# A change to a kernel

A Trainium2 kernel in raw Bass. Each change is traced through the code before it is run; then its result is given, and at the end why.

## The inputs

From the reference program:

~~~python
D_MODEL = 1024
BATCH = 1
SEQ = 256
DEPTH = 1
CHUNK = 64
RNN_WIDTH = 1024
RNN_BLOCKS = 16
RNN_BLOCK_DIM = RNN_WIDTH // RNN_BLOCKS
CONV_WIDTH = 4
LRU_C = 8.0
FOX_HEADS = 16
FOX_HEAD_DIM = 64
FOX_WIDTH = FOX_HEADS * FOX_HEAD_DIM
QUERY_BLOCK = 128
N_BRANCHES = 2
IN_COLS = 2 * RNN_WIDTH + 3 * FOX_WIDTH + FOX_HEADS + N_BRANCHES * D_MODEL
N_EXPERTS = 32
TOP_K = 4
D_FF = 1024
SWIGLU_LIMIT = 7.0
SWIGLU_ALPHA = 1.702
RMS_EPS = 1e-6
kernel_name = "hybrid_rglru_fox_moe_block"
_drawn_inputs = setup_inputs
def setup_inputs(seed: int = 0) -> dict:
    key = jax.random.key(seed)
    ks = jax.random.split(key, 24)
    f32 = jnp.float32
    nrm = lambda k, shape, scale: jax.random.normal(k, shape, f32) * scale
    u = jax.random.uniform(ks[9], (RNN_WIDTH,), f32, 0.9, 0.999)
    sig_l = u ** (1.0 / LRU_C)
    lru_lambda = jnp.log(sig_l) - jnp.log1p(-sig_l)
    return {
        "x": nrm(ks[0], (BATCH, SEQ, D_MODEL), 1.0),
        "g_mix": 1.0 + nrm(ks[1], (D_MODEL,), 0.02),
        "w_in": nrm(ks[2], (D_MODEL, IN_COLS), D_MODEL ** -0.5),
        "conv_w": nrm(ks[3], (CONV_WIDTH, RNN_WIDTH), CONV_WIDTH ** -0.5),
        "conv_b": nrm(ks[4], (RNN_WIDTH,), 0.01),
        "w_rg": nrm(ks[5], (RNN_BLOCKS, RNN_BLOCK_DIM, RNN_BLOCK_DIM), RNN_BLOCK_DIM ** -0.5),
        "b_rg": nrm(ks[6], (RNN_WIDTH,), 0.01),
        "w_ig": nrm(ks[7], (RNN_BLOCKS, RNN_BLOCK_DIM, RNN_BLOCK_DIM), RNN_BLOCK_DIM ** -0.5),
        "b_ig": nrm(ks[8], (RNN_WIDTH,), 0.01),
        "lru_lambda": lru_lambda,
        "b_f": 2.0 + nrm(ks[10], (FOX_HEADS,), 0.1),
        "w_lru_out": nrm(ks[11], (RNN_WIDTH, D_MODEL), RNN_WIDTH ** -0.5),
        "w_fox_out": nrm(ks[12], (FOX_WIDTH, D_MODEL), FOX_WIDTH ** -0.5),
        "w_o": nrm(ks[13], (D_MODEL, D_MODEL), D_MODEL ** -0.5),
        "g_ffn": 1.0 + nrm(ks[14], (D_MODEL,), 0.02),
        "w_router": nrm(ks[15], (D_MODEL, N_EXPERTS), D_MODEL ** -0.5),
        "b_router": nrm(ks[16], (N_EXPERTS,), 0.01),
        "w_gate_up": nrm(ks[17], (N_EXPERTS, D_MODEL, 2 * D_FF), D_MODEL ** -0.5),
        "b_gate_up": nrm(ks[18], (N_EXPERTS, 2 * D_FF), 0.01),
        "w_down": nrm(ks[19], (N_EXPERTS, D_FF, D_MODEL), D_FF ** -0.5),
        "b_down": nrm(ks[20], (N_EXPERTS, D_MODEL), 0.01),
        "g_final": 1.0 + nrm(ks[21], (D_MODEL,), 0.02),
    }
def setup_inputs(seed=0):
    import zlib
    import numpy as np
    out = dict(_drawn_inputs(seed))
    spreads = {}
    factors = {'b_rg': 26.616, 'b_ig': 25.74, 'b_gate_up': 8.0, 'b_down': 8.0, 'g_final': 20.972}
    for name, (base, spread) in spreads.items():
        noise = np.random.default_rng([zlib.crc32(name.encode()), seed]).standard_normal(out[name].shape)
        drawn = base * np.exp(spread * noise) if base else spread * noise
        out[name] = __import__('jax').numpy.asarray(drawn.astype(out[name].dtype))
    for name, factor in factors.items():
        out[name] = (out[name] * factor).astype(out[name].dtype)
    return out
~~~

## The kernel

This version passes the check below. Parts that the changes do not touch are left out, as marked.

~~~python
import math
from contextlib import ExitStack
import numpy as np
import concourse.bass as bass
from concourse import mybir
F32 = mybir.dt.float32
F32R = mybir.dt.float32r
I32 = mybir.dt.int32
ALU = mybir.AluOpType
ACT = mybir.ActivationFunctionType
AX = mybir.AxisListType
P = 128
S, D = 256, 1024
TT = S // P
KT = D // P
HEADS, HD = 16, 64
N_EXP, TOP_K, FF = 32, 4, 1024
CONV = 4
RMS_EPS = 1e-6
LRU_C = 8.0
LIMIT, ALPHA = 7.0, 1.702
MASKED = -1e30
BIG = 3.0e38
CC = 256
CHUNK = 2048
MIX_RING = 5
SLOTS = 64
ROUNDS = S // SLOTS
PAIRS = N_EXP // 2
GU_CHUNKS, DN_CHUNKS = KT, KT // 2
EXP_CHUNKS = GU_CHUNKS + DN_CHUNKS
ALL_CHUNKS = N_EXP * EXP_CHUNKS
C_LRU, C_K, C_Q, C_V, C_LG, C_GL, C_GF, C_WL, C_WF, C_WO = (4 * i for i in range(10))
MIX_CHUNKS = 40
W_IN_COL = {C_LRU: 0, C_K: 3072, C_Q: 2048, C_V: 4096, C_LG: 1024, C_GL: 5136, C_GF: 6160}
F_COL = 5120
assert MIX_CHUNKS % MIX_RING == 0
def together(e0):
    return [(e, c) for lo, hi in ((0, GU_CHUNKS), (GU_CHUNKS, EXP_CHUNKS)) for e in (e0, e0 + 1) for c in range(lo, hi)]
ORDER = together(0) + [(e, c) for e in range(2, N_EXP - 2) for c in range(EXP_CHUNKS)] + together(N_EXP - 2)
PLACE = {ec: q for q, ec in enumerate(ORDER)}
SCRATCH = 1024
N_PLACES = 24
PAIR_AT = [0, 2, 4, 6, 8, 10, 20, 22, 12, 14, 16, 18]
# ... lines 45 to 52 stand in the diff
    for turn, h in enumerate(range(N_PLACES + SINGLES, QUAD_FROM, 2)):
        loads.append((h, 2, PAIR_AT[(turn + SINGLES // 2) % len(PAIR_AT)]))
    for turn, h in enumerate(range(QUAD_FROM, ALL_CHUNKS, 4)):
        p = QUAD_AT[turn % len(QUAD_AT)]
        if h < QUAD_TO:
            loads.append((h, 4, p))
        elif h < ALL_CHUNKS - 2 * DN_CHUNKS:
            loads += [(h, 2, p), (h + 2, 2, p + 2)]
# ... lines 61 to 81 stand in the diff
                 w_lru_out, w_fox_out, w_o, g_ffn, w_router, b_router, w_gate_up, b_gate_up,
                 w_down, b_down, g_final, out):
    ctx = ExitStack()
    with ctx:
        def sb(name, shape, dt=F32):
            return ctx.enter_context(nc.sbuf_tensor(name, shape, dt))
        def bank(name):
            return ctx.enter_context(nc.psum_tensor(name, [P, 512], F32))
        def sem(name):
            return ctx.enter_context(nc.semaphore(name))
        def alias(name, shape, dt, at):
            return nc.alloc_sbuf_tensor_at(name, shape, dt, offset=at)
        BUF = 4 * CHUNK
        PADDED = 4 * KT * (S + CONV - 1)
        slab_bytes = 26 * BUF + PADDED
        sb("slab", [P, slab_bytes // 4])
        where = [nc.sbuf_base - slab_bytes]
        def take(n=BUF):
            at = where[0]
            where[0] += n
            return at
        def room(name, n):
            sb(name, [P, n // 4])
            return nc.sbuf_base - n
        in_order = ["spare", "spare2", "spare3", "spare4", "spare5", "spare6", "spare7", "lg", "k", "v", "q", "att", "xc", "mix2",
                    "mix3", "whi0", "r", "i", "whi1", "mix4", "mix0", "hl", "mix1", "lp"]
        place_at = [take(PADDED if n == "lp" else BUF) for n in in_order]
        at = dict(zip(in_order, place_at))
        mix_at = [at[f"mix{i}"] for i in range(MIX_RING)]
        mix = [alias(f"mix{i}", [P, CHUNK], F32, at) for i, at in enumerate(mix_at)]
        whi_at = [at[f"whi{i}"] for i in range(2)]
        w_hi = [alias(f"w_hi{i}", [P, KT, CC], F32R, at) for i, at in enumerate(whi_at)]
        w_lo = [alias(f"w_lo{i}", [P, KT, CC], F32R, at) for i, at in enumerate(mix_at)]
        k_at, lg_at, q_at, v_at, hl_at, xc_at, lp_at = (at[n] for n in ("k", "lg", "q", "v", "hl", "xc", "lp"))
        hh_at, x_at = take(), take()
        x_sb = alias("x_sb", [P, TT, D], F32, x_at)
        hT_hi = alias("hT_hi", [P, KT, S], F32R, hh_at)
# ... lines 119 to 137 left out
        bias = [alias(f"bias{i}", [P, 3 * P], F32, b) for i, b in enumerate((bias_at, probs_at + 2 * 4 * 2 * 3 * P))]
# ... lines 139 to 170 left out
        assert [place_at[p] for p in FIRST] == [at[n] for n in (
# ... lines 172 to 174 left out
        slot = [alias(f"slot{i}", [P, CHUNK], F32, p) for i, p in enumerate(place_at)]
        pairs = {i: alias(f"pair{i}", [P, 2 * CHUNK], F32, place_at[i]) for i in sorted({p for _, n, p in LOADS if n == 2})}
        quads = {i: alias(f"quad{i}", [P, 4 * CHUNK], F32, place_at[i]) for i in QUAD_AT}
        spill = 8
        yo = slot[YO_PLACE].rearrange("p (t d) -> p t d", t=TT)
        h2T_mid, h2T_tail = (alias(n, [P, 2, S], F32, gl_at + 4 * 512 * i) for i, n in enumerate(("h2T_mid", "h2T_tail")))
# ... lines 181 to 186 left out
        gfin_b = slot[GFIN_PLACE][:, 0:D]
        junk = [slot[GFIN_PLACE][:, D:2 * D], yo[:, 1, :]]
# ... lines 189 to 202 left out
        route_at = room("route", sum(4 * TT * w for _, w in widths))
        lg, rep, top8, msk, expw = (alias(n, [P, TT, w], F32, route_at + 4 * TT * sum(x for _, x in widths[:i]))
                                    for i, (n, w) in enumerate(widths))
# ... lines 206 to 215 left out
        ps, (pt, po) = ([both[:, 0:512], both[:, 512:1024]] for both in acc_pair)
        ga, gb = bank("ga"), bank("gb")
        ob = [po, ga]
        gate_banks = [ps, [ga, gb]]
        v_banks = [[pj[0], po], [pj[1], gb]]
        xT_bank = [ps[0], ps[1], pt, po]
        acc = [[ps[0], ps[1]], [pt, po]]
        out_banks = [[pt, po], pj]
        sig_first, sig = ps[0], pj[0]
        quarter_bank = [ga, gb, ps[0], ps[1]]
        pos_at = [bank[:, 256:256 + N_EXP] for bank in (ga, pj[1])]
        mix_loaded = [sem(f"mix{i}_loaded") for i in range(MIX_RING)]
        loaded = [sem(f"slot{i}_loaded") for i in range(N_PLACES)]
        x_loaded = [sem(f"x{t}_loaded") for t in range(TT)]
        rows_loaded, gatew_loaded, small_loaded, late_loaded = (
            sem(n) for n in ("rows_loaded", "gatew_loaded", "small_loaded", "late_loaded"))
# ... lines 232 to 255 left out
        sumsq2, sumsq2_ready, rms2, combT_psum, combT_ready, h2T_psum, h2T_ready, router_psum, neg_top, exp_top, mask_ready, pos_psum = (
            sem(n) for n in ("sumsq2", "sumsq2_ready", "rms2", "combT_psum", "combT_ready", "h2T_psum", "h2T_ready", "router_psum", "neg_top",
# ... lines 258 to 264 left out
        selw_transposed, selwt_ready, act_transposed, actT_ready, y_ready, scattered = (
            sem(n) for n in ("selw_transposed", "selwt_ready", "act_transposed", "actT_ready", "y_ready",
# ... lines 267 to 279 left out
                pair, half = divmod(c - g, 2)
                col = W_IN_COL[g] + pair * 2 * CC
                return w_in[half * D // 2:(half + 1) * D // 2, col:col + 2 * CC].rearrange("(k p) n -> p k n", p=P)
            if g == C_WO:
                half, pair = divmod(c - g, 2)
                return w_o[half * D // 2:(half + 1) * D // 2, pair * 2 * CC:(pair + 1) * 2 * CC].rearrange("(k p) n -> p k n", p=P)
            if g in W_IN_COL:
                w, col = w_in, W_IN_COL[g] + (c - g) * CC
            else:
                w, col = {C_WL: w_lru_out, C_WF: w_fox_out, C_WO: w_o}[g], (c - g) * CC
            return w[:, col:col + CC].rearrange("(k p) n -> p k n", p=P)
        @block.sync
        def _(sp):
            for t in range(TT):
                sp.dma_start(x_sb[:, t, :], x[0, t * P:(t + 1) * P, :]).then_inc(x_loaded[t], 16)
            def load_src(e, c, n):
                if c < GU_CHUNKS:
                    rows, i0 = w_gate_up[bass.ds(e, 1), c // 4 * 4 * P:(c // 4 + 1) * 4 * P, :], c % 4
                else:
                    j, i0 = divmod(c - GU_CHUNKS, 2)
                    rows = w_down[bass.ds(e, 1), 4 * j * P:4 * (j + 1) * P, :]
                return rows.rearrange("e (p i) n -> p (e i n)", i=4)[:, i0 * CHUNK:(i0 + n) * CHUNK]
            free_after = {mix_at[i]: (lambda c=MIX_CHUNKS - MIX_RING + i: sp.wait_ge(chunk_done, c + 1)) for i in range(MIX_RING)}
            for name in ("spare", "spare2", "spare3", "spare4", "spare5", "spare6", "spare7"):
                free_after[at[name]] = lambda: None
            free_after[lg_at] = lambda: sp.wait_ge(ylru_ready, 1)
            free_after[k_at] = lambda: sp.wait_ge(s_psum, HEADS)
            free_after[probs_at] = lambda: sp.wait_ge(o_psum, HEADS)
            free_after[v_at] = lambda: sp.wait_ge(o_psum, HEADS)
            free_after[q_at] = lambda: (sp.wait_ge(o_hi_ready, 2), sp.wait_ge(o_lo_ready, 2))
            free_after[hl_at] = lambda: sp.wait_ge(chunk_done, C_WF + 4)
            free_after[lp_at] = lambda: sp.wait_ge(merged_ready, 5)
            free_after[xc_at] = lambda: (sp.wait_ge(m_hi_ready, 5), sp.wait_ge(m_lo_ready, 5))
            free_after[whi_at[0]] = lambda: sp.wait_ge(chunk_done, MIX_CHUNKS - 1)
            def load_expert(load):
                h, n, p = LOADS[load]
                e, c = ORDER[h]
                if AFTER[load] < 0:
                    free_after[place_at[p]]()
# ... lines 319 to 329 stand in the diff
                sp.dma_start(bias[head % 2][:, :], decay_rows[head:head + 1, :].broadcast_to([P, 3 * P])).then_inc(bias_loaded[head % 2], 16)
            for c in range(MIX_CHUNKS):
                if c == 4:
                    sp.wait_ge(preset, 2)
                    sp.dma_start(wf[:, :, 0:HEADS], w_in[:, F_COL:F_COL + HEADS].rearrange("(k p) n -> p k n", p=P)).then_inc(small_loaded, 16)
                    sp.dma_start(bf[:, :], b_f.rearrange("(h a) -> h a", a=1)).then_inc(small_loaded, 16)
                    sp.dma_start(wr[:, :, :].rearrange("p (m i) n -> p m (i n)", i=4),
                                 w_router.rearrange("(m p i) n -> p m (i n)", p=P, i=4)).then_inc(small_loaded, 16)
                    sp.dma_start(brt[:, :], b_router.rearrange("(a n) -> a n", a=1).broadcast_to([P, N_EXP])).then_inc(small_loaded, 16)
                if c in EARLY:
                    load_expert(EARLY[c])
                if c >= MIX_RING:
                    sp.wait_ge(chunk_done, c - MIX_RING + 1)
                if c == 0:
                    for part, landed in enumerate((first_front, mix_loaded[0])):
                        ks = slice(part * KT // 2, (part + 1) * KT // 2)
                        sp.dma_start(mix[0].rearrange("p (k n) -> p k n", k=KT)[:, ks, :], mixer_chunk_src(0)[:, ks, :]).then_inc(landed, 16)
                    continue
                sp.dma_start(mix[c % MIX_RING].rearrange("p (k n) -> p k n", k=KT // 2 if c // 4 * 4 in (C_V, C_WO) else KT),
                             mixer_chunk_src(c)).then_inc(mix_loaded[c % MIX_RING], 16)
                if c == C_V + 3:
                    sp.wait_ge(cum_ready, 1)
                    sp.dma_start(decay_rows[:, 0:P], fz[:, 3, 0:P]).then_inc(decay_stored, 16)
                    sp.dma_start(decay_rows[:, P:], fz[:, 3, :]).then_inc(decay_stored, 16)
                    sp.wait_ge(decay_stored, 32)
                    load_bias(0)
                    load_bias(1)
                elif C_V + 5 <= c < C_V + 3 + HEADS:
                    load_bias(c - (C_V + 3))
                if c == 7:
                    for w, first in ((w_rg, 0), (w_ig, 1)):
                        heads = w.rearrange("(j two) i o -> two i j o", two=2)
                        for h in range(2):
                            o0 = HD * ((first + h) % 2)
                            sp.dma_start(gate_w[HD * h:HD * h + HD, :, o0:o0 + HD], heads[h]).then_inc(gatew_loaded, 16)
            load_expert(len(EARLY))
            sp.wait_ge(logits_ready, HEADS)
            for q in range(4):
                sp.dma_start(bgu[q * N_EXP:(q + 1) * N_EXP, :], b_gate_up[:, q * 512:(q + 1) * 512]).then_inc(late_loaded, 16)
            def load_halves(load, part):
                h, _, p = LOADS[load]
                cols = slice(part * CHUNK // 2, (part + 1) * CHUNK // 2)
                sp.dma_start(pairs[p][:, :].rearrange("p (c x) -> p c x", c=2)[:, :, cols],
                             load_src(*ORDER[h], 2).rearrange("p (c x) -> p c x", c=2)[:, :, cols]).then_inc(loaded[p], 16)
            for load in range(len(EARLY) + 1, BY_HALVES[0]):
                if place_at[LOADS[load][2]] == at["mix2"]:
                    sp.wait_ge(chunk_done, C_WO + 2)
                    load_halves(BY_HALVES[0], 0)
                load_expert(load)
            sp.wait_ge(half_chunk, 3)
            load_halves(BY_HALVES[2], 0)
            sp.wait_ge(chunk_done, MIX_CHUNKS)
            load_halves(BY_HALVES[0], 1)
            load_halves(BY_HALVES[2], 1)
            for load in range(BY_HALVES[-1] + 1, len(LOADS) - 1):
                if load == BDN_LOAD:
                    sp.wait_ge(selw_ready, 1)
                    for g in range(4):
                        sp.dma_start(bdn[g * N_EXP:(g + 1) * N_EXP, :], b_down[:, g * CC:(g + 1) * CC]).then_inc(late_loaded, 16)
                load_expert(load)
            h, _, p = LOADS[-1]
            sp.wait_ge(chunk_done, MIX_CHUNKS + AFTER[-1] + 1)
            for part, landed in enumerate((loaded[p], end_loaded)):
                cols = slice(part * CHUNK // 2, (part + 1) * CHUNK // 2)
                sp.dma_start(slot[p][:, cols], load_src(*ORDER[h], 1)[:, cols]).then_inc(landed, 16)
# ... lines 395 to 398 left out
            with sp.If(over > 0):
                sp.wait_ge(chunk_done, MIX_CHUNKS + ALL_CHUNKS)
                with sp.Fori(1, ROUNDS) as r:
                    with sp.Fori(0, N_EXP) as e:
                        for c in range(EXP_CHUNKS):
                            sp.wait_ge(chunk_done, r * ALL_CHUNKS + e * EXP_CHUNKS + (MIX_CHUNKS + c - EXP_CHUNKS + 1))
                            sp.dma_start(slot[spill + c][:, :], load_src(e, c, 1)).then_inc(loaded[spill + c], 16)
            sp.end_ifs()
            for n, (t, h) in enumerate(((0, 0), (0, 1), (1, 0))):
# ... lines 408 to 412 left out
        def _(g):
# ... lines 414 to 442 left out
            g.tensor_tensor(w_lo[0][:, KT // 2:, :], mix[0][:, CHUNK // 2:].rearrange("p (k n) -> p k n", k=KT // 2),
# ... lines 444 to 457 left out
        def _(act):
# ... lines 459 to 524 left out
            for part, ready in enumerate((second_hi_front, hi_ready)):
# ... lines 526 to 540 left out
            for c in range(KT):
# ... lines 542 to 555 left out
                for j in (c, c + 1):
                    act.wait_ge(gates_psum, j + 1)
                    for gates, b_at, first in ((R, V_BRG, 0), (I, V_BIG, 1)):
                        for h in range(2):
                            o0, rows_h = HD * ((first + h) % 2), slice(HD * h, HD * h + HD)
# ... lines 561 to 564 left out
            for s in range(HEADS + 2):
# ... lines 566 to 574 left out
                if s < HEADS:
                    act.wait_ge(logits_ready, s + 1)
                    for q, (lo, hi) in enumerate(((0, P), (P, 3 * P))):
# ... lines 578 to 659 left out
            def sigmoid_of(n, to=sig):
                act.wait_ge(gate_ready, n + 1)
                act.activation(to[:, :], gate, ACT.Sigmoid, scale=ALPHA).then_inc(sig_ready, 1)
            def actT_copy(n, to=actT, src=pj[0]):
                act.wait_ge(act_transposed, n + 1)
                act.activation(to, src[:, :].rearrange("p (j h s) -> p j h s", h=2, s=SLOTS), ACT.Identity).then_inc(actT_ready, 1)
            def selWT_copy(p, src=pj[1]):
                act.wait_ge(selw_transposed, p + 1)
                act.activation(selWT, src[:, :].rearrange("p (i n) -> p i n", i=2), ACT.Identity).then_inc(selwt_ready, 1)
            def Y_copy(n, chunks=None):
                act.wait_ge(chunk_done, n * EXP_CHUNKS + (MIX_CHUNKS + EXP_CHUNKS) if chunks is None else chunks)
# ... lines 671 to 690 left out
            for n in range(2, N_EXP - 1):
# ... lines 692 to 702 left out
                if n == COMB_AT:
                    act.wait_ge(combT_psum, 1)
                    act.activation(combT, pj[1][:, 0:S], ACT.Identity).then_inc(combT_ready, 1)
# ... lines 706 to 713 left out
            with act.If(over > 0):
                with act.Fori(1, ROUNDS) as r:
                    with act.Fori(0, PAIRS) as p:
# ... lines 717 to 727 left out
            act.end_ifs()
# ... lines 729 to 747 left out
        def _(dve):
# ... lines 749 to 803 left out
            def taps(c, first, last):
                dve.wait_ge(tap_ready, 2 * c + 2)
                for i in range(first, last + 1):
# ... lines 807 to 875 left out
            for s in range(HEADS + 2):
                if 1 <= s <= HEADS:
# ... lines 878 to 880 left out
                    for q, (lo, hi) in enumerate(((0, P), (P, 3 * P))):
# ... lines 882 to 888 left out
                if s < HEADS:
                    dve.wait_ge(bias_masked, s + 1)
                    dve.wait_ge(s_psum, s + 1)
                    link(v.tensor_tensor(L[:, s % 2, :], ps[s % 2][:, 0:3 * P], bias[s % 2][:, :], ALU.add))
# ... lines 893 to 960 left out
            def build_onehot(p):
                v.tensor_copy(onehot[:, :, :].rearrange("p (i h) s -> p i h s", i=2),
                              half_pick[:, bass.ds(p * 2, 2), :].unsqueeze(3).broadcast_to([P, 2, 2, SLOTS])).then_inc(onehot_ready, 1)
# ... lines 964 to 967 left out
            def add_residual(pair, t):
                return v.tensor_tensor(strips(pair, t).rearrange("q i n -> q n i"),
                                       x_sb[:, t, pair * 512:(pair + 1) * 512].rearrange("q (n i) -> q n i", i=4),
                                       out_banks[pair][t][:, :].rearrange("q (n i) -> q n i", i=4), ALU.add)
            dve.wait_ge(chunk_done, C_WO + 3)
            for t in range(TT):
                add_residual(0, t).then_inc(dve_evac, 1)
            def add_last(t):
                add_residual(1, t).then_inc(x2_last, 1)
# ... lines 977 to 1039 left out
            def build_sel_at(p, marks):
                v.tensor_tensor(sel, iota[:, :, :].unsqueeze(1).broadcast_to([P, TT, 2, SLOTS]),
                                pos[:, :, bass.ds(p * 2, 2)].unsqueeze(3).broadcast_to([P, TT, 2, SLOTS]),
# ... lines 1043 to 1046 left out
            def weigh_sel_at(p, marks):
                wide = [P, 2, 2, SLOTS]
                halves = [selW[:, t, :, :].rearrange("p i (u s) -> p i u s", u=2) for t in range(TT)]
                for t in range(TT):
                    v.tensor_tensor(halves[t], iota[:, :, :].unsqueeze(1).broadcast_to(wide),
                                    pos[:, t, bass.ds(p * 2, 2)].unsqueeze(2).unsqueeze(3).broadcast_to(wide),
                                    ALU.is_equal).then_inc(marked, 1)
                dve.wait_ge(marked, marks + 3)
                for t in range(TT):
                    ins = v.tensor_tensor(halves[t], halves[t],
                                          comb[:, t, bass.ds(p * 2, 2)].unsqueeze(2).unsqueeze(3).broadcast_to(wide), ALU.mult)
# ... lines 1058 to 1063 left out
            def glu_of(n, chunks=None, sig=sig):
                dve.wait_ge(chunk_done, n * EXP_CHUNKS + (MIX_CHUNKS + GU_CHUNKS) if chunks is None else chunks)
# ... lines 1066 to 1095 left out
            for n in range(N_EXP):
# ... lines 1097 to 1101 left out
                if n % 2 and p < PAIRS:
# ... lines 1103 to 1107 left out
                    dve.wait_ge(chunk_done, n * EXP_CHUNKS + (MIX_CHUNKS + GU_CHUNKS + 1))
# ... lines 1109 to 1114 left out
            with dve.If(over > 0):
                with dve.Fori(1, ROUNDS) as r:
# ... lines 1117 to 1119 left out
                    with dve.Fori(0, PAIRS) as p:
# ... lines 1121 to 1123 left out
                        dve.wait_ge(chunk_done, n * EXP_CHUNKS + MIX_CHUNKS)
# ... lines 1125 to 1131 left out
            dve.end_ifs()
# ... lines 1133 to 1156 left out
        def _(pe):
            mm = nc.tensor.matmul
            pe.wait_ge(ident_ready, 1)
            def stay_awake(count, to=pj[1]):
                for _ in range(count):
                    mm(to[:, 0:P], ident[:, :], ident[:, :], start=True, stop=True)
            stay_awake(8)
            pe.wait_ge(norm_loaded, 16)
            nc.tensor.transpose(gb[:, 0:KT], rows[V_GMIX:V_GMIX + KT, :], ident[0:KT, 0:KT]).then_inc(vec_psum, 1)
            stay_awake(8)
# ... lines 1167 to 1186 left out
            def v_chunk(c):
# ... lines 1188 to 1196 left out
                for t in range(TT):
                    for m in range(KT // 2):
# ... lines 1199 to 1201 left out
                        for n, (w, x_) in enumerate(((w_hi[b], hT_hi), (w_hi[b], hT_lo), (w_lo[r], hT_hi))):
# ... lines 1203 to 1206 left out
            def chunk(c):
# ... lines 1208 to 1213 left out
                for a, k in [(a, k) for a in range(2) for k in range(KT)]:
                    if a == 0 and k == KT // 2:
                        pe.wait_ge(lo_back_ready, c)
                    for n, (w, x_) in enumerate(((w_hi[b], a_hi), (w_hi[b], a_lo), (w_lo[r], a_hi))):
                        to = gb[:, 0:S] if c == C_WF + 3 and a else pj[b][:, a * S:(a + 1) * S]
                        last = mm(to, w[:, k, a * P:(a + 1) * P], x_[:, k, :], start=(k == 0 and n == 0), stop=(k == KT - 1 and n == 2))
# ... lines 1220 to 1222 left out
            def out_slice(c, t, m):
                half, pair = divmod(c - C_WO, 2)
                k, b, r = half * KT // 2 + m, c % 2, c % MIX_RING
                for n, (w, x_) in enumerate(((w_hi[b], y_hi), (w_hi[b], y_lo), (w_lo[r], y_hi))):
# ... lines 1227 to 1247 left out
            def first_chunk():
                front, rear = range(0, KT // 2), range(KT // 2, KT)
                def product(w, x_, k, first=False, end=False):
                    for a in range(2):
                        last = mm((pj[0], gb)[a][:, 0:S], w[0][:, k, a * P:(a + 1) * P], x_[:, k, :], start=first, stop=end)
# ... lines 1253 to 1256 left out
                for k in front:
                    if k % 2 == 0:
                        if k:
                            stay_awake(1, pj[1])
                        pe.wait_ge(hT_hi_ready, k // 2 + 1)
                    product(w_hi, hT_hi, k, first=(k == 0))
# ... lines 1263 to 1314 left out
            for s in range(HEADS + 2):
                if s < HEADS and s % 2 == 0:
# ... lines 1317 to 1323 left out
                    for q, (c0, n) in enumerate(((0, P), (P, 2 * P))):
                        for h in range(2):
                            r0 = HD * h
                            last = mm(ps[h][:, c0:c0 + n], Q[r0:r0 + HD, j, q * P:(q + 1) * P], K[r0:r0 + HD, j, 0:n],
# ... lines 1328 to 1369 left out
                        last = nc.tensor.transpose(acc[c // 2][c % 2][:, j * S + t * P:j * S + (t + 1) * P],
                                                   x2[:, t, (2 * c + j) * P:(2 * c + j + 1) * P], ident[:, :])
                last.then_inc(h2T_psum, 1)
            def route(c, t):
                for k in (2 * c, 2 * c + 1):
                    last = mm((ga, gb)[t][:, 0:N_EXP], h2T_at(k)[:, t * P:(t + 1) * P], wr[:, k, :], start=(k == 0),
                              stop=(k == KT - 1))
                return last
            def last_chunk():
                pe.wait_ge(hi_ready, MIX_CHUNKS - 1)
                pe.wait_ge(lo_front_ready, MIX_CHUNKS)
                for t in range(TT):
                    for m in range(KT // 2):
                        if t == 0 and m == KT // 4:
                            pe.wait_ge(lo_back_ready, MIX_CHUNKS - 1)
                        if t == 1 and m == 0:
                            x2_transpose(0)
                            x2_transpose(1)
                        if t == 1 and m == 1:
                            x2_transpose(2, (0,))
                            x2_transpose(3, (0,))
                        if t == 1 and m == KT // 2 - 1:
                            pe.wait_ge(h2T_ready, 2)
                            route(0, 0)
                            route(1, 0)
                            pe.wait_ge(h2T_ready, 3)
                            route(2, 0)
                            pe.wait_ge(h2T_last, 1)
                            route(3, 0).then_inc(router_psum, 1)
                        last = out_slice(MIX_CHUNKS - 1, t, m)
                        if m == (KT // 2 - 1, KT // 4 - 1)[t]:
                            last.then_inc(half_chunk, 1)
                last.then_inc(chunk_done, 1)
            for c in range(3):
                out_chunk(C_WO + c)
            pe.wait_ge(wr_ready, 1)
            pe.wait_ge(ri_ready, 4 * KT)
# ... lines 1407 to 1412 stand in the diff
            pe.wait_ge(mask_ready, 1)
            mm(pos_at[0], tri, msk[:, 0, :], start=True, stop=True).then_inc(pos_psum, 1)
            mm(pos_at[1], ones, msk[:, 0, :], start=True, stop=False)
            pe.wait_ge(h2T_ready, 4)
            route(2, 1)
            pe.wait_ge(h2T_last, 2)
            route(3, 1).then_inc(router_psum, 1)
            def transpose_max():
                pe.wait_ge(maxp_ready, 1)
                nc.tensor.transpose(po[0:1, 0:P], stat[:, 36:37], ident[:, :]).then_inc(maxT_psum, 1)
            def add_residual(t, h):
                mm(acc[t][h][:, :], ident[:, :], as_read(x2)[:, t, h, :, :].rearrange("q i n -> q n i"), start=False, stop=True,
                   skip_group_check=True)
            def gather_half(b):
                for k in range(b * KT // 2, (b + 1) * KT // 2):
                    for t in range(TT):
                        last = mm((ga, gb)[b][:, k % 4 * P:(k % 4 + 1) * P], x2[:, t, k * P:(k + 1) * P], sel[:, t, :, :],
                                  start=(t == 0), stop=(t == TT - 1))
                last.then_inc(gathered, 1)
            def gate_up_bias(i, start=True):
                for b in range(2):
                    half = slice(b * 2 * N_EXP, (b + 1) * 2 * N_EXP)
                    mm(pj[b][:, :], onehot[half, 2 * i:2 * i + 2, :].rearrange("p h s -> p (h s)"), bgu[half, :], start=start,
                       stop=False, skip_group_check=not start)
            def gate_up(i, chunk_at, first=False, rear=None, between=None):
                if not first:
                    gate_up_bias(i)
                for c in range(GU_CHUNKS):
                    w = chunk_at(c)
                    if between:
                        between(c)
                    if first and c == 3:
                        gather_tile(2, 1)
                        gather_tile(3, 1)
                    if first and c % 4 < 2:
                        pe.wait_ge(first_by_act, c // 2 + c % 2 + 1)
                    elif first and c % 2 == 0:
                        pe.wait_ge(first_by_dve, c // 4 + 1)
                    if first and c == 2:
                        pe.wait_ge(late_loaded, 64)
# ... lines 1453 to 1456 left out
                    for q in range(4):
                        h = SLOTS * (q % 2)
                        last = mm(pj[q // 2][h:h + SLOTS, :], hg[:, c, i, :], w[:, q * 512:(q + 1) * 512],
                                  start=(first and c == 0), stop=(c == GU_CHUNKS - 1), skip_group_check=first)
                    last.then_inc(chunk_done, 1)
            def transpose_selW(to=pj[1]):
                for i in range(2):
                    for t in range(TT):
                        last = nc.tensor.transpose(to[:, (i * TT + t) * P:(i * TT + t + 1) * P], selW[:, t, i, :], ident[:, :])
                last.then_inc(selw_transposed, 1)
            def transpose_act(to=pj[0]):
                for j in range(4):
                    last = nc.tensor.transpose(to[:, j * P:(j + 1) * P],
                                               up.rearrange("p (r i) -> p i r", i=4)[:, j, :], ident[:, :])
                last.then_inc(act_transposed, 1)
            def transpose_comb():
                for t in range(TT):
                    for g in range(4):
                        last = mm(pj[1][g * N_EXP:(g + 1) * N_EXP, t * P:(t + 1) * P], comb[:, t, :], ident[:, :], start=True, stop=True)
                last.then_inc(combT_psum, 1)
            def add_down_bias():
                for step in range(2):
                    for t, g in ((0, step), (0, step + 2), (1, 1 - step), (1, 3 - step)):
                        rows_g = slice(g * N_EXP, (g + 1) * N_EXP)
                        mm(acc[t][g // 2][:, g % 2 * CC:(g % 2 + 1) * CC], combT[rows_g, t * P:(t + 1) * P], bdn[rows_g, :],
                           start=False, stop=True, skip_group_check=True).then_inc(combT_psum, 1)
                    pe.wait_ge(combT_psum, 5 + 4 * step)
            def down(i, chunk_at, actT=actT, to=gb, which=range(DN_CHUNKS), second_half=None):
                for c in which:
                    w = chunk_at(GU_CHUNKS + c)
                    for a in range(2):
                        f = 2 * c + a
                        if second_half and f == KT - 1:
                            second_half()
                        for q in range(2):
                            h = SLOTS * q
                            last = mm(to[h:h + SLOTS, :], actT[:, f % 4, f // 4, :],
                                      w[:, a * D + q * 512:a * D + (q + 1) * 512], start=(f == 0), stop=(f == KT - 1))
                    last.then_inc(chunk_done, 1)
            def scatter(i, t, first=False, Y=Y, signal=None):
                for q in range(2):
                    h = SLOTS * q
                    last = mm(acc[t][q][:, :], selWT[h:h + SLOTS, i, t * P:(t + 1) * P], Y[h:h + SLOTS, :],
                              start=first, stop=True, skip_group_check=True)
# ... lines 1501 to 1519 left out
            def chunk_of(n, c):
                h = PLACE[n, c]
                load = LOAD_OF[h]
                if h == LOADS[load][0] and load not in BY_HALVES[1::2]:
                    pe.wait_ge(loaded[PLACE_OF[h]], 16 * COUNT[load])
                first, n_halves, p = LOADS[load]
                if load in BY_HALVES:
                    side = (load - BY_HALVES[0]) % 2
                    return pairs[p - side][:, bass.ts(side, CHUNK)]
                return {1: slot, 2: pairs, 4: quads}[n_halves][p][:, bass.ts(h - first, CHUNK)]
# ... lines 1530 to 1537 left out
            gate_up(0, lambda c: chunk_of(0, c), first=True)
# ... lines 1539 to 1543 left out
            gate_up(1, lambda c: chunk_of(1, c), between=early_transposes)
            pe.wait_ge(actT_ready, 1)
            down(0, lambda c: chunk_of(0, c), actT_first)
            pe.wait_ge(act_ready, 2)
            transpose_act()
            pe.wait_ge(y_ready, 1)
            gather_half(1)
            pe.wait_ge(selwt_ready, 1)
            for t in range(TT):
                scatter(0, t, True)
            pe.wait_ge(actT_ready, 2)
            pe.wait_ge(hgb_ready, 1)
            down(1, lambda c: chunk_of(1, c))
            def up_to_act(p, i, n, chunk_at, last=False):
                if i == 0:
                    pe.wait_ge(hga_ready, p)
                    pe.wait_ge(onehot_ready, p + 1)
                else:
                    pe.wait_ge(selwt_ready, p + 1)
                gate_up(i, chunk_at, rear=p if i == 0 else None)
                if not last:
                    if i == 0:
                        pe.wait_ge(sel_ready, p + 2)
                    else:
                        pe.wait_ge(y_ready, n)
                    gather_half(i)
                if i == 0:
                    pe.wait_ge(selw_ready, p + 1)
                    pe.wait_ge(up_ready, n + 1)
                    transpose_selW(ga if last else pj[1])
                pe.wait_ge(y_ready, n)
                scatter(1 - i, 0)
                pe.wait_ge(act_ready, n + 1)
                transpose_act(gb if last else pj[0])
                scatter(1 - i, 1)
            def before_down(p, i, n):
                pe.wait_ge(actT_ready, n + 1)
# ... lines 1581 to 1620 stand in the diff
            pe.wait_ge(selwt_ready, PAIRS)
            down(0, lambda c: chunk_of(N_EXP - 2, c), actT_late, which=range(0, 2))
            pe.wait_ge(act_ready, N_EXP)
            transpose_act()
            down(0, lambda c: chunk_of(N_EXP - 2, c), actT_late, which=range(2, 4))
            pe.wait_ge(actT_ready, N_EXP)
            down(1, lambda c: chunk_of(N_EXP - 1, c), to=ga, which=range(0, 1))
            pe.wait_ge(y_ready, N_EXP - 1)
            scatter(0, 0)
            down(1, lambda c: chunk_of(N_EXP - 1, c), to=ga, which=range(1, DN_CHUNKS), second_half=lambda: pe.wait_ge(end_loaded, 16))
            scatter(0, 1)
            over = pe.value_load(flag_i[0:1, 0:1], min_val=0, max_val=1)
            pe.wait_ge(y_ready, N_EXP)
            for t in range(TT):
                scatter(1, t, Y=Y_last, signal=bank_done)
            with pe.If(over > 0):
                with pe.Fori(1, ROUNDS) as r:
                    with pe.Fori(0, PAIRS) as p:
                        pair = r * PAIRS + p
                        pe.wait_ge(sel_ready, pair + 1)
                        gather_half(0)
                        gather_half(1)
                        pe.wait_ge(hga_ready, pair)
                        pe.wait_ge(hgb_ready, pair)
                        pe.wait_ge(onehot_ready, pair + 1)
                        for i in range(2):
                            n = r * N_EXP + p * 2 + i
                            def chunk_at(c):
                                pe.wait_ge(loaded[spill + c], n * 16 + 16 * (TOTAL[spill + c] - N_EXP + 1))
                                return slot[spill + c][:, :]
                            gate_up(i, chunk_at)
                            pe.wait_ge(act_ready, n + 1)
                            if i == 0:
                                pe.wait_ge(selw_ready, pair + 1)
                                transpose_selW()
                            transpose_act()
                            pe.wait_ge(actT_ready, n + 1)
                            pe.wait_ge(selwt_ready, pair + 1)
                            down(i, chunk_at)
# ... lines 1660 to 1662 left out
            pe.end_ifs()
_INS = ["x", "g_mix", "w_in", "conv_w", "conv_b", "w_rg", "b_rg", "w_ig", "b_ig", "lru_lambda", "b_f", "w_lru_out",
        "w_fox_out", "w_o", "g_ffn", "w_router", "b_router", "w_gate_up", "b_gate_up", "w_down", "b_down", "g_final"]
def kernel(**inputs):
# ... lines 1667 to 1670 left out
    for name in _INS:
        a = np.ascontiguousarray(inputs[name])
        arrays[f"in_{name}"] = a
        args.append(nc.dram_tensor(f"in_{name}", a.shape, mybir.dt.from_np(a.dtype), kind="ExternalInput").ap())
# ... lines 1675 to 1678 left out
~~~

## The check

Each version is built for the chip and then run in the instruction-level simulator with its race detector on. The run must end, and the outputs must be finite and agree with the reference within bounds. A version can fail by a data race, a semaphore race, a deadlock, NaN or inf, wrong values, a read of memory that it has not written, or a refusal by the build. The simulator fills memory that was never written with NaN and refuses most reads of bytes that still belong to an earlier tile.

## Change 1, to the kernel above

~~~diff
--- before.py
+++ after.py
@@ -45,8 +45,7 @@
 SINGLES = 12
 QUAD_AT = [0, 4, 8, 20, 12, 16]
 FIRST = [p + i for p in PAIR_AT for i in range(2)]
-COMB_AT = 8
-RESIDUAL_AT = 6
+COMB_AT = 14
 QUAD_FROM, QUAD_TO = EXP_CHUNKS * 8, EXP_CHUNKS * (N_EXP - 4)
 def plan():
     loads = [(h, 1, FIRST[h % N_PLACES]) for h in range(N_PLACES + SINGLES)]
@@ -61,21 +60,26 @@
         else:
             loads += [(h + m, 1, p + m) for m in range(4)]
     return loads
-LOOPED = range(QUAD_FROM // (2 * EXP_CHUNKS) + 1, QUAD_TO // (2 * EXP_CHUNKS))
+LOOPED = range(1, 14)
+IN_TURNS = range(2 * EXP_CHUNKS * LOOPED[0], 2 * EXP_CHUNKS * (LOOPED[-1] + 1))
 LOADS = plan()
 BY_HALVES = range(N_PLACES - 4, N_PLACES)
-AFTER, COUNT, LOAD_OF, PLACE_OF, TOTAL = [], [], {}, {}, [0] * N_PLACES
+AFTER, COUNT, SIGNAL, LOAD_OF, PLACE_OF, TOTAL = [], [], [], {}, {}, [0] * N_PLACES
 _last = {}
 for _i, (_h, _n, _p) in enumerate(LOADS):
     AFTER.append(max((_last.get(_p + _m, -1) for _m in range(_n))))
-    TOTAL[_p] += 1 if _i not in BY_HALVES else 2 * (_i in BY_HALVES[::2])
-    COUNT.append(TOTAL[_p])
+    if _h in IN_TURNS:
+        SIGNAL.append((QUAD_AT[(_h - IN_TURNS[0]) // 4 % len(QUAD_AT)], _n))
+    else:
+        SIGNAL.append((_p, 1 if _i not in BY_HALVES else 2 * (_i in BY_HALVES[::2])))
+    TOTAL[SIGNAL[-1][0]] += SIGNAL[-1][1]
+    COUNT.append(TOTAL[SIGNAL[-1][0]])
     for _m in range(_n):
         _last[_p + _m] = _h + _m
         LOAD_OF[_h + _m], PLACE_OF[_h + _m] = _i, _p + _m
 EARLY = {12: 0, 14: 1, 16: 2, 18: 3, 20: 4, 22: 5, 24: 6, 29: 7, 33: 8, 36: 9, 37: 10, 38: 11}
 GFIN_PLACE, YO_PLACE = 0, 4
-BDN_LOAD = next(i for i, (h, _, _) in enumerate(LOADS) if h >= 6 * EXP_CHUNKS)
+BDN_LOAD = next(i for i, (h, _, _) in enumerate(LOADS) if h >= 11 * EXP_CHUNKS)
 NVEC = 72
 V_GMIX, V_CONVW, V_CONVB, V_BRG, V_BIG, V_LAM, V_GFFN = 0, 8, 40, 48, 56, 64, 72
 def hybrid_block(nc, x, g_mix, w_in, conv_w, conv_b, w_rg, b_rg, w_ig, b_ig, lru_lambda, b_f,
@@ -319,11 +323,12 @@
                 else:
                     sp.wait_ge(chunk_done, MIX_CHUNKS + AFTER[load] + 1)
                 to = {1: slot, 2: pairs, 4: quads}[n][p]
+                s, units = SIGNAL[load]
                 if n < 4 or c < GU_CHUNKS:
-                    sp.dma_start(to[:, :], load_src(e, c, n)).then_inc(loaded[p], 16)
+                    sp.dma_start(to[:, :], load_src(e, c, n)).then_inc(loaded[s], 16 * units)
                 else:
                     sp.dma_start(to[:, :].rearrange("p (m x) -> p m x", m=2),
-                                 w_down[bass.ds(e, 1), :, :].rearrange("e (m p i) n -> p (e m) (i n)", m=2, p=P)).then_inc(loaded[p], 16)
+                                 w_down[bass.ds(e, 1), :, :].rearrange("e (m p i) n -> p (e m) (i n)", m=2, p=P)).then_inc(loaded[s], 16 * units)
             def load_bias(head):
                 if head >= 2:
                     sp.wait_ge(logits_ready, head - 1)
@@ -1407,6 +1412,7 @@
             last_chunk()
             route(0, 1)
             route(1, 1)
+            stay_awake(2, ps[0])
             x2_transpose(2, (1,))
             x2_transpose(3, (1,))
             pe.wait_ge(prefix_ready, 2)
@@ -1581,40 +1587,41 @@
                 if i == 1:
                     pe.wait_ge(hgb_ready, p + 1)
             def chunk_in_turn(p, i, c):
-                h = 2 * EXP_CHUNKS * LOOPED[0] + i * EXP_CHUNKS + c
-                load = LOAD_OF[h]
-                for turn, at_p in enumerate(LOOPED):
-                    there = LOAD_OF[h + 2 * EXP_CHUNKS * turn]
-                    assert LOADS[there][1:] == LOADS[load][1:] and COUNT[there] == COUNT[load] + turn
-                    assert PLACE[2 * at_p + i, c] == h + 2 * EXP_CHUNKS * turn
-                first, n_halves, place = LOADS[load]
-                if h == first:
-                    pe.wait_ge(loaded[place], p * 16 + 16 * (COUNT[load] - LOOPED[0]))
-                return {2: pairs, 4: quads}[n_halves][place][:, bass.ts(h - first, CHUNK)]
-            for n in [*range(2, 2 * LOOPED[0]), *range(2 * LOOPED[-1] + 2, N_EXP - 2)]:
+                h = IN_TURNS[0] + i * EXP_CHUNKS + c
+                place = QUAD_AT[h // 4 % len(QUAD_AT)]
+                last = h // 4 * 4 + 3
+                units = COUNT[LOAD_OF[last]]
+                for at_p in LOOPED:
+                    turn = 2 * EXP_CHUNKS * (at_p - LOOPED[0])
+                    assert PLACE[2 * at_p + i, c] == h + turn and PLACE_OF[h + turn] == place + h % 4
+                    assert SIGNAL[LOAD_OF[last + turn]][0] == place and COUNT[LOAD_OF[last + turn]] == units + 4 * (at_p - LOOPED[0])
+                if h % 4 == 0:
+                    pe.wait_ge(loaded[place], p * 64 + 16 * (units - 4 * LOOPED[0]))
+                return quads[place][:, bass.ts(h % 4, CHUNK)]
+            with pe.Fori(LOOPED[0], LOOPED[-1] + 1) as turn:
+                for one in range(2):
+                    def chunk_at(c):
+                        return chunk_in_turn(turn, one, c)
+                    up_to_act(turn, one, turn * 2 + one, chunk_at)
+                    before_down(turn, one, turn * 2 + one)
+                    if one == 0:
+                        with pe.If(turn == COMB_AT // 2):
+                            transpose_comb()
+                            pe.wait_ge(late_loaded, 128)
+                            pe.wait_ge(combT_ready, 1)
+                            add_down_bias()
+                            for t in range(TT):
+                                for h in range(2):
+                                    add_residual(t, h)
+                        pe.end_ifs()
+                    down(one, chunk_at)
+            for n in range(2 * LOOPED[-1] + 2, N_EXP - 2):
                 p, i = divmod(n, 2)
-                if n == 2 * LOOPED[-1] + 2:
-                    with pe.Fori(LOOPED[0], LOOPED[-1] + 1) as turn:
-                        for one in range(2):
-                            def chunk_at(c):
-                                return chunk_in_turn(turn, one, c)
-                            up_to_act(turn, one, turn * 2 + one, chunk_at)
-                            before_down(turn, one, turn * 2 + one)
-                            down(one, chunk_at)
                 def chunk_at(c):
                     return chunk_of(n, c)
                 up_to_act(p, i, n, chunk_at)
                 before_down(p, i, n)
-                if n == COMB_AT:
-                    pe.wait_ge(selwt_ready, p + 1)
-                    transpose_comb()
                 down(i, chunk_at)
-                if n == COMB_AT:
-                    pe.wait_ge(late_loaded, 128)
-                    pe.wait_ge(combT_ready, 1)
-                    add_down_bias()
-                if RESIDUAL_AT <= n < RESIDUAL_AT + 2 * TT:
-                    add_residual((n - RESIDUAL_AT) // 2, n % 2)
             up_to_act(PAIRS - 1, 0, N_EXP - 2, lambda c: chunk_of(N_EXP - 2, c), last=True)
             gate_up(1, lambda c: chunk_of(N_EXP - 1, c))
             pe.wait_ge(actT_ready, N_EXP - 1)
~~~

### Trace

1. The diff, in order.
   - Constants: `COMB_AT` goes from 8 to 14. `RESIDUAL_AT` goes.
   - Plan: `LOOPED` becomes turns 1..13. `IN_TURNS` is chunks 24..335. `SIGNAL` gives each load a semaphore and a unit count. `BDN_LOAD` moves to h >= 132.
   - Sync queue: expert loads increment `loaded[s]` by `16 * units`.
   - PE after `route(1, 1)`: `stay_awake(2, ps[0])` is added.
   - PE main loop: experts 2..27 run in one `Fori`, `chunk_in_turn` waits once per four chunks, and the combine block sits under `pe.If(turn == COMB_AT // 2)` before `down`. The block's former `pe.wait_ge(selwt_ready, p + 1)` is gone, and `add_residual` moves into it.

2. Do the places line up for `quads[place]`? Chunk 24 is a single at `FIRST[0] = 0`, and `QUAD_AT[6 % 6] = 0`. Chunks 28 and 32 sit at 4 and 8. Chunk 36 is the first pair, `PAIR_AT[6] = 20`, and `QUAD_AT[3] = 20`. Chunks 40 and 44 give 12 and 16. Chunk 96 is the first quad, at place 0, with 18 % 6 = 0. The cycle is 24 chunks, so turn 13 (312..335) also matches. Places are consecutive `BUF` takes, so four slots form one quad. Closed.

3. Are the counts right? Place 0: chunk 0 gives 1 unit, chunks 24..27 give four, so `units` is 5. At turn 1 the wait is 64 + 16*(5 - 4) = 80 = 16*5. At turn 7 it is 448 + 16 = 464 = 16*29. At turn 13 it is 832 + 16 = 848 = 16*53. Place 16 starts with 2 units from the halves load 20, then two pairs at 44 and 46 give 6; the wait at turn 1 is 64 + 32 = 96. Singles, pairs and quads all add four units per turn, so the asserts hold.

4. Several DMAs now share one semaphore. Can a partial sum meet a wait? The Trainium skill's DMA page warns that two in flight on one semaphore can fill each other's count. Here the PE waits only for the sum of the whole group, and the next group on that place waits for `MIX_CHUNKS + AFTER[load] + 1`, which follows the PE's wait. At turn 1, loads 24..27 must all land for 80, and chunk 120's lap cannot have started. Closed.

5. Can waiting for the whole group hang? Chunk 27's load needs chunk 3 done, and chunk 47's needs chunk 23. Both precede the PE's wait. Chunks from 336 signal their own place with one unit, matching `chunk_of`, which uses `PLACE_OF[h]` and `COUNT[load]`. The overflow waits use `TOTAL`, which was accumulated on the same semaphores. Closed.

6. `bdn`: `late_loaded` gets 64 from `bgu` and 64 from `bdn`. The second set is issued just before load 132, whose predecessors need chunks near 107. The PE's wait for 128 comes at expert 14, chunk 168 onward. It is met.

7. `stay_awake(2, ps[0])` writes `ps[0][:, 0:128]`, which held the x2 transpose of c = 0. `last_chunk` already waited for `h2T_ready` 2, and `route(0, 0)` and `route(0, 1)` read the copied result, so the bank has been evacuated. The next use of the bank, as gather, is a later PE write. No conflict shows.

8. The accumulators in the combine block: `combT_psum` is 1 after the transposes, then `add_down_bias` waits for 5 and 9. Step 0 writes `acc[0][0]`, `acc[0][1]`, `acc[1][0]` and `acc[1][1]` from row groups 0, 2, 1 and 3. Step 1 starts only after 5, so no bank gets two row tiles at once. `add_residual` follows 9 with K = 128 and `start=False`. The block runs once, at turn 7, so fixed thresholds suit it.

9. `transpose_comb` writes `pj[1]` from column 0 to 255. What was in `pj[1]`? In `up_to_act(7, 0, 14)`, `transpose_selW(ga if last else pj[1])` fills `pj[1]` with all four blocks, 512 columns. `selWT_copy(7)` on ScalarE reads the whole bank and then increments `selwt_ready` to 8. Between that and `transpose_comb` the PE issues `scatter(1, 0)`, waits for `act_ready` 15, issues `transpose_act` and `scatter(1, 1)`, and then `before_down` waits for `actT_ready` 15. For i = 0 there is nothing else in `before_down`.

10. Does `actT_ready` 15 imply that `selWT_copy(7)` has read `pj[1]`? `actT_copy` reads `pj[0]` and has its own semaphore. It would cover the other copy only if ScalarE issues `selWT_copy` first. The lines holding that order are left out. The printed evidence: `scatter(1, 1)` for the previous pair reads `selWT` after `transpose_act`, so the new `selWT` may only be written after that scatter, while the activation transpose is available earlier. That favours `actT_copy` first. `up_to_act` for i = 1 also waits for `selwt_ready, p + 1` before `gate_up` overwrites `pj[1]`, although `before_down` has already waited for `actT_ready` of the same pair. That wait would be idle if `actT_ready` covered it. The overflow code and the tail likewise wait for both.

11. So at turn 7 the PE can issue `transpose_comb` into `pj[1]` while ScalarE still has `selWT_copy(7)` to run. The old code closed this with `pe.wait_ge(selwt_ready, p + 1)` directly before the transposes. The Trainium skill's PSUM page says TensorE writing and ScalarE reading one bank and quadrant together is a collision. The same overlap would also replace part of the transposed selection with `comb`.

12. Could the combine block hang? The PE now waits for `combT_ready` before `down(0)` of expert 14. ScalarE must reach the `COMB_AT` copy without needing expert 14's down chunks. A `Y_copy(14)` ahead of it would block, but its place is not printed, so this stays only possible.

13. Weighing: the load semaphores, places, counts and accumulator order hold. The fault standing on printed lines is the unguarded reuse of `pj[1]`, and the hang depends on unseen order. The forecast is a data race on that bank at turn 7; it would pass only if the hidden ScalarE order puts `selWT_copy` before `actT_copy`.

Verdict before the run: it fails with a data race (chance of passing: 27 in 100).

### Result

The version read memory that it had not written, or went out of bounds.

~~~text
RuntimeError: Attempt to read data for sbuf tensor quad0_119 (id: 91) accessed memory that's potentially conflicting with
  - slot0_83 (line 97, 
~~~

## Why change 1 failed

Another version passed the same check. Against the failing version:

~~~diff
--- before.py
+++ after.py
@@ -322,12 +322,15 @@
                     free_after[place_at[p]]()
                 else:
                     sp.wait_ge(chunk_done, MIX_CHUNKS + AFTER[load] + 1)
-                to = {1: slot, 2: pairs, 4: quads}[n][p]
                 s, units = SIGNAL[load]
+                if h in IN_TURNS:
+                    to = quads[p - h % 4][:, h % 4 * CHUNK:(h % 4 + n) * CHUNK]
+                else:
+                    to = {1: slot, 2: pairs, 4: quads}[n][p][:, :]
                 if n < 4 or c < GU_CHUNKS:
-                    sp.dma_start(to[:, :], load_src(e, c, n)).then_inc(loaded[s], 16 * units)
+                    sp.dma_start(to, load_src(e, c, n)).then_inc(loaded[s], 16 * units)
                 else:
-                    sp.dma_start(to[:, :].rearrange("p (m x) -> p m x", m=2),
+                    sp.dma_start(to.rearrange("p (m x) -> p m x", m=2),
                                  w_down[bass.ds(e, 1), :, :].rearrange("e (m p i) n -> p (e m) (i n)", m=2, p=P)).then_inc(loaded[s], 16 * units)
             def load_bias(head):
                 if head >= 2:
@@ -1606,6 +1609,7 @@
                     before_down(turn, one, turn * 2 + one)
                     if one == 0:
                         with pe.If(turn == COMB_AT // 2):
+                            pe.wait_ge(selwt_ready, COMB_AT // 2 + 1)
                             transpose_comb()
                             pe.wait_ge(late_loaded, 128)
                             pe.wait_ge(combT_ready, 1)
~~~

The message names `quad0` as the tensor read and `slot0` as the owner. `QUAD_FROM` is 96, so `plan` loads chunks 24 to 35 as singles and 36 to 95 as pairs. Sync picks `to = {1: slot, 2: pairs, 4: quads}[n][p]`, so chunks 24 to 27 land through `slot[0]` to `slot[3]`. The loop now starts at turn 1, and `chunk_in_turn` always returns `quads[place][:, bass.ts(h % 4, CHUNK)]`. For expert 2, h = 24 gives place 0, so PE waits for 80 and reads those bytes as `quad0`, likely the pair reported.

The rule comes from the check and the message: most reads under another alias, of bytes written under one tensor, are refused. Repair hunk 1 writes each `IN_TURNS` load through `quads[p - h % 4][:, h % 4 * CHUNK:(h % 4 + n) * CHUNK]`, which is the reader's tensor.

That satisfies the check without moving a byte. `slot` and `quads` take their offsets from the same `place_at`, and p - h % 4 plus the column offset is the same address. The wait for 80 covers all four loads, and the Trainium skill's DMA page says the full count means the data landed. By the code, only the simulator's check objects to this fault; on a chip the same bytes would be read (not run).

The trace in hindsight. Step 2 went wrong: "Places are consecutive `BUF` takes, so four slots form one quad. Closed." It compared addresses and never asked under which tensor sync had written them, though it named chunk 24 a single and chunk 36 a pair. `chunk_of` showed the rule: it chooses `{1: slot, 2: pairs, 4: quads}[n_halves]`, the writer's own name. The removed `chunk_in_turn` did the same for pairs and quads, asserted equal `LOADS[...][1:]`, and started at turn 5, chunk 120, after the singles and pairs.

Step 4's "chunk 120's lap" names the wrong lap: place 0's next lap is chunk 48, whose load needs chunk 25 done. Its conclusion holds.

Steps 9 to 11 named a second fault at turn 7, far later than expert 2. Repair hunk 2 adds `pe.wait_ge(selwt_ready, COMB_AT // 2 + 1)`, that is 8, so the passing version lacks that gap. Whether the failing version would race there is not run; step 12's hang did not occur in the passing version. Step 13 was wrong that the `pj[1]` reuse was the fault standing on printed lines: the alias mismatch stood there too, and the run stopped on it instead of on the forecast data race.

To carry over. When a loop's range is widened and its reads go through one alias, check for every trip which alias the DMA wrote through; equal addresses and semaphore counts do not satisfy this simulator.
